# A change to a kernel

A Trainium2 kernel in Tile for eight cores. Each change is traced through the code before it is run; then its result is given, and at the end why.

## The inputs

From the reference program:

~~~python
D_MODEL = 2048
BATCH = 1
SEQ = 256
DEPTH = 2
HEAD_DIM = 128
FOX_HEADS = 8
DSA_HEADS = 8
IDX_HEADS = 16
IDX_DIM = 64
IDX_TOPK_MAX = 256
SWA_HEADS = 32
SWA_KV_HEADS = 4
SWA_HEAD_DIM = 64
SWA_WINDOW = 128
Q_BLOCK = 128
DSA_Q_BLOCK = 64
ROPE_THETA = 10000.0
EPS = 1e-6
NEG = -1e30
FOX_W = FOX_HEADS * HEAD_DIM
DSA_W = DSA_HEADS * HEAD_DIM
SWA_W = SWA_HEADS * SWA_HEAD_DIM
SWA_KV_W = SWA_KV_HEADS * SWA_HEAD_DIM
EVEN_SPLITS = [FOX_W, FOX_W, FOX_W, FOX_W, FOX_HEADS,
               DSA_W, DSA_W, DSA_W, DSA_W,
               IDX_HEADS * IDX_DIM, IDX_DIM, IDX_HEADS]
EVEN_IN = sum(EVEN_SPLITS)
ODD_SPLITS = [SWA_W, SWA_KV_W, SWA_KV_W, SWA_W]
ODD_IN = sum(ODD_SPLITS)
N_EVEN = (DEPTH + 1) // 2
N_ODD = DEPTH // 2
kernel_name = "hybrid_fox_dsa_swa_gated"
_drawn_inputs = setup_float32
def setup_float32(seed: int = 0) -> dict:
    key = jax.random.key(0)
    ks = jax.random.split(key, 13)
    nrm = lambda k, shape, s: jax.random.normal(k, shape, jnp.float32) * s
    gain = lambda k, shape: 1.0 + 0.02 * jax.random.normal(k, shape, jnp.float32)
    return {
        "x": nrm(ks[0], (BATCH, SEQ, D_MODEL), 1.0),
        "norm_even": gain(ks[1], (N_EVEN, D_MODEL)),
        "w_in_even": nrm(ks[2], (N_EVEN, D_MODEL, EVEN_IN), D_MODEL ** -0.5),
        "b_f_even": nrm(ks[3], (N_EVEN, FOX_HEADS), 0.1),
        "g_qk_fox": gain(ks[4], (N_EVEN, 2, HEAD_DIM)),
        "g_qk_dsa": gain(ks[5], (N_EVEN, 2, HEAD_DIM)),
        "g_kidx": gain(ks[6], (N_EVEN, IDX_DIM)),
        "w_out_even": nrm(ks[7], (N_EVEN, FOX_W + DSA_W, D_MODEL), (FOX_W + DSA_W) ** -0.5),
        "norm_odd": gain(ks[8], (N_ODD, D_MODEL)),
        "w_in_odd": nrm(ks[9], (N_ODD, D_MODEL, ODD_IN), D_MODEL ** -0.5),
        "g_qk_swa": gain(ks[10], (N_ODD, 2, SWA_HEAD_DIM)),
        "sinks": nrm(ks[11], (N_ODD, SWA_HEADS), 0.5),
        "w_out_odd": nrm(ks[12], (N_ODD, SWA_W, D_MODEL), SWA_W ** -0.5),
    }
def setup_float32(seed=0):
    import zlib
    import numpy as np
    out = dict(_drawn_inputs(seed))
    spreads = {}
    factors = {'norm_even': 3.835,
     'b_f_even': 4.288,
     'g_qk_fox': 8.0,
     'g_qk_dsa': 8.0,
     'g_kidx': 6.165,
     'norm_odd': 8.0,
     'g_qk_swa': 8.0,
     'sinks': 33.726}
    for name, (base, spread) in spreads.items():
        noise = np.random.default_rng([zlib.crc32(name.encode()), seed]).standard_normal(out[name].shape)
        drawn = base * np.exp(spread * noise) if base else spread * noise
        out[name] = __import__('jax').numpy.asarray(drawn.astype(out[name].dtype))
    for name, factor in factors.items():
        out[name] = (out[name] * factor).astype(out[name].dtype)
    return out
def setup_inputs():
    return {k: jnp.asarray(v).astype(jnp.bfloat16) for k, v in setup_float32(0).items()}
~~~

## The kernel

This version passes the check below. Parts that the changes do not touch are left out, as marked.

~~~python
import numpy as np
import ml_dtypes
import concourse.bass as bass
from concourse import mybir
F32 = mybir.dt.float32
F32R = mybir.dt.float32r
BF = mybir.dt.bfloat16
F16 = mybir.dt.float16
ALU = mybir.AluOpType
ACT = mybir.ActivationFunctionType
AX = mybir.AxisListType
EPS = 1e-6
NEG = -1e30
# ... lines 14 to 19 left out
def _consts():
# ... lines 21 to 35 left out
    causal = np.where(i[None, :] <= i[:, None], 0.0, NEG).astype(np.float32)
    win0 = np.where(i[None, :] > i[:, None], 0.0, NEG).astype(np.float32)
    for c in range(8):
# ... lines 39 to 49 left out
        perb.append(np.concatenate([win0, causal, ident * (1 - fox)], 1))
# ... lines 51 to 54 left out
def kernel(tc, ins, outs):
    nc = tc.nc
    V, S, G, T = nc.vector, nc.scalar, nc.gpsimd, nc.tensor
# ... lines 58 to 73 left out
    def after(d, src, why):
        tc.add_manual_dep(
            d.ins, src.ins.name,
            mybir.DependencyInfo(mybir.DependencyClass.Sync, mybir.DependencyReason.DATA),
            reason=why)
    from contextlib import ExitStack
    with ExitStack() as es:
        cp = es.enter_context(tc.sbuf_pool(name="cp", bufs=1))
        wk = es.enter_context(tc.sbuf_pool(name="wk", bufs=2))
        ps = es.enter_context(tc.psum_pool(name="ps", bufs=2))
        def acc(shape=(128, 512), dt=F32):
            return ps.tile(list(shape), dt, name="acc", tag="acc", bufs=4)
        def tp(shape, dt):
            return ps.tile(list(shape), dt, name="tp", tag="tp", bufs=2)
        def sp(shape, dt=F32):
            return ps.tile(list(shape), dt, name="sps", tag="s", bufs=2)
# ... lines 90 to 99 left out
        identB = cp.tile([128, 128], BF, name="identB")
        S.dma_start(out=identB[:], in_=d_ident[:, :])
        S.dma_start(out=gx[:], in_=ins["norm_even"][0].rearrange("(a b) -> a b", b=128))
# ... lines 103 to 108 left out
        def load_wi(c):
            sl = slice(c * 4, (c + 1) * 4)
# ... lines 111 to 138 left out
        yall = [cp.tile([128, 8, 2, 128], F16, name=f"yall{t}") for t in range(2)]
        xall = [[cp.tile([128, 8, 128], F16, name=f"xall{t}{m}") for m in range(2)] for t in range(2)]
        sall = [cp.tile([128, 8, 1], F32, name=f"sall{t}") for t in range(2)]
        y2a = cp.tile([128, 8, 2, 128], F16, name="y2a")
        y2b = [cp.tile([128, 8, 128], F16, name=f"y2b{j}") for j in range(2)]
        oall = [cp.tile([128, 8, 256], BF, name=f"oall{t}") for t in range(2)]
        cc = es.enter_context(tc.collective(
            replica_groups=groups, sems=17,
            shared_outs=[rq[:], rk[:], mrecv[:]] + [b[t][:] for b in (yall, xall[0], xall[1], sall, y2b, oall) for t in range(2)] + [y2a[:]]))
        sems = iter(cc.sems)
        def bcast(dst, src, **kw):
            s = next(sems)
            n = cc.remote_dma_broadcast_einops(dst, src, remote_sem=s, **kw)
            cc.wait_inc(s, n, acquire=[dst])
        def warm(dst, rhs, n):
            for _ in range(n):
                T.matmul(dst[:], lhsT=rhs[:, 0:128], rhs=rhs, start=True, stop=True)
# ... lines 156 to 166 left out
        onesH = cp.tile([128, 128], F16, name="onesH")
        G.memset(onesH[:], 1.0)
        neg1 = cp.tile([128, 4], F32, name="neg1")
        G.memset(neg1[:], -1.0)
        oneB = cp.tile([128, 2], BF, name="oneB")
        G.memset(oneB[:], 1.0)
        identH = cp.tile([128, 128], F16, name="identH")
        G.tensor_copy(out=identH[:], in_=identB[:])
        identF_t = cp.tile([128, 128], F32, name="identF")
        G.tensor_copy(out=identF_t[:], in_=identB[:])
        identF = identF_t[:]
        xh = cp.tile([128, 16, 256], F16, name="xh")
        xl = cp.tile([128, 16, 128], F16, name="xl", tag="shF")
# ... lines 180 to 182 left out
        xps = [acc((128, 4, 256), BF) for c in range(4)]
        def xtr(c):
            for j in range(4):
                for t in range(2):
                    T.transpose(xps[c][:, j, t * 128:(t + 1) * 128], x[c][:, t, j * 128:(j + 1) * 128], identB[:])
        xtr(0)
        gxp = sp([128, 16], BF)
        T.transpose(gxp[:], gx[:], identB[0:16, 0:16])
        gxT = cp.tile([128, 16], F32, name="gxT")
        V.tensor_copy(out=gxT[:], in_=gxp[:])
        for c in range(1, 4):
            xtr(c)
        def ssq(c, t):
            jk2 = wk.tile([128, 512], BF, name="jk2", bufs=1)
            V.tensor_tensor_reduce(out=jk2[:], in0=x[c][:, t, :], in1=x[c][:, t, :], scale=1.0, scalar=0.0,
                                   op0=ALU.mult, op1=ALU.add, accum_out=ssx[:, t, c:c + 1])
        def xevac(c):
            for j in range(4):
# ... lines 201 to 203 left out
                else:
                    S.activation(out=xr[c][:, j, :], in_=xps[c][:, j, :], func=ACT.Identity, scale=gxT[:, kt:kt + 1])
                if j % 2 == 1:
                    G.tensor_copy(out=xh[:, kt - 1:kt + 1, :], in_=xr[c][:, j - 1:j + 1, :])
# ... lines 208 to 223 left out
        for c in range(1, 4):
            for t in range(2):
                jk = wk.tile([128, 512], BF, name="jk", bufs=1)
                S.activation(out=jk[:], in_=x[c][:, t, :], func=ACT.Square, accum_out=ssx[:, t, c:c + 1])
        ownt = bass.ds((pid_t % 2) * 128, 128)
        u = sp([128, 256])
        uk = sp([128, 80])
# ... lines 231 to 238 left out
        V.tensor_tensor(out=gc[:, 0], in0=gki[:], in1=co64, op=ALU.mult)
        V.tensor_tensor(out=gc[:, 1, 0:32], in0=gki[:, 32:64], in1=so64[:, 0:32], op=ALU.mult)
        V.tensor_tensor(out=gc[:, 1, 32:64], in0=gki[:, 0:32], in1=so64[:, 32:64], op=ALU.mult)
        msx = cp.tile([128, 2], F32, name="msx")
        V.tensor_reduce(out=msx[:], in_=ssx[:], axis=AX.X, op=ALU.add)
        V.tensor_scalar(out=msx[:], in0=msx[:], scalar1=1.0 / 2048, scalar2=EPS, op0=ALU.mult, op1=ALU.add)
        epsx = cp.tile([128, 2], F32, name="epsx")
        V.tensor_scalar(out=epsx[:], in0=msx[:], scalar1=EPS, scalar2=None, op0=ALU.mult)
        epso = cp.tile([128, 1], F32, name="epso")
        V.tensor_copy(out=epso[:], in_=epsx[:, bass.ds(pid_v % 2, 1)])
# ... lines 249 to 253 left out
        G.memset(z[:, 256:384], 0.0)
        t2 = wk.tile([128, 4, 2, 32], F32, name="t2", bufs=1)
        uq = u[:, 0:256].rearrange("p (h f d) -> p h f d", h=4, f=2)
        V.tensor_tensor(out=z[:, 0:256].rearrange("p (h d) -> p h d", h=4), in0=u[:, 0:256].rearrange("p (h d) -> p h d", h=4),
                        in1=co64.unsqueeze(1).to_broadcast([128, 4, 64]), op=ALU.mult)
        for f in range(2):
            V.tensor_tensor(out=t2[:, :, f], in0=uq[:, :, 1 - f], in1=so64[:, 32 * f:32 * f + 32].unsqueeze(1).to_broadcast([128, 4, 32]), op=ALU.mult)
        rik = cp.tile([128, 1], F32, name="rik")
        jk3 = cp.tile([128, 64], F32, name="jk3")
        S.activation(out=jk3[:], in_=uk[:, 0:64], func=ACT.Square, accum_out=rik[:])
        V.tensor_copy(out=z[:, 256:260], in_=uk[:, bass.ds((pid_v // 2) * 4 + 64, 4)])
        V.tensor_tensor(out=z[:, 0:256], in0=z[:, 0:256], in1=t2[:].rearrange("p a b d -> p (a b d)"), op=ALU.add)
        S.activation(out=rik[:], in_=rik[:], func=ACT.Ln, scale=1.0 / 64, bias=epso[:])
        S.activation(out=rik[:], in_=rik[:], func=ACT.Exp, scale=-0.5)
        t3 = wk.tile([128, 2, 64], F32, name="t3", bufs=1)
        V.scalar_tensor_tensor(out=t3[:, 0], in0=uk[:, 0:64], scalar=rik[:], in1=gc[:, 0], op0=ALU.mult, op1=ALU.mult)
        V.scalar_tensor_tensor(out=t3[:, 1, 0:32], in0=uk[:, 32:64], scalar=rik[:], in1=gc[:, 1, 0:32], op0=ALU.mult, op1=ALU.mult)
        V.scalar_tensor_tensor(out=t3[:, 1, 32:64], in0=uk[:, 0:32], scalar=rik[:], in1=gc[:, 1, 32:64], op0=ALU.mult, op1=ALU.mult)
        V.tensor_tensor(out=zkb[:].rearrange("p (a d) -> p a d", a=2),
                        in0=t3[:, 0].unsqueeze(1).to_broadcast([128, 2, 64]),
                        in1=t3[:, 1].unsqueeze(1).to_broadcast([128, 2, 64]), op=ALU.add)
        payk = cp.tile([128, 32], F32, name="payk")
        rsx = cp.tile([128, 2], F32, name="rsx")
        S.activation(out=rsx[:], in_=msx[:], func=ACT.Ln)
        S.activation(out=rsx[:], in_=rsx[:], func=ACT.Exp, scale=-0.5)
        def idx_exchange():
            zp = sp([128, 3, 128])
            for b in range(3):
                T.transpose(zp[:, b], z[:, b * 128:(b + 1) * 128], identF)
            S.copy(out=pay[:], in_=zp[:])
            zk = sp([128, 128])
# ... lines 285 to 289 left out
        qk_ps = [acc() for t in range(2)]
        wrs = {}
        def conv(c):
            wr = wrs[c] = wk.tile([128, 2, 512], F32R, name="wr", bufs=4)
            if c in (0, 1, 2):
                G.tensor_copy(out=wr[:], in_=wqk[c])
            elif c in (3, 5, 7):
                V.tensor_copy(out=wr[:], in_=wqk[c])
            else:
                S.copy(out=wr[:], in_=wqk[c])
# ... lines 300 to 309 left out
        def tables1():
            G.tensor_scalar(out=gsl2[:].rearrange("p a b d -> p (a b d)"), in0=gqd[:], scalar1=f_dsa, scalar2=None, op0=ALU.mult)
            G.tensor_scalar(out=gsel[:], in0=gqf[:], scalar1=f_fox, scalar2=None, op0=ALU.mult)
            G.tensor_tensor(out=gsel[:], in0=gsel[:], in1=gsl2[:].rearrange("p a b d -> p (a b d)"), op=ALU.add)
            gs4 = gsel[:].rearrange("p (q f d) -> p q f d", q=2, f=2)
            for f in range(2):
                G.tensor_copy(out=gsl2[:, :, f], in_=gs4[:, :, 1 - f])
            for t in range(2):
                G.tensor_tensor(out=A1[:, t], in0=gsel[:].rearrange("p (q d) -> p q d", q=2),
                                in1=c128[:, t].unsqueeze(1).to_broadcast([128, 2, 128]), op=ALU.mult)
                G.tensor_tensor(out=B1[:, t], in0=gsl2[:].rearrange("p q f d -> p q (f d)"),
                                in1=s128[:, t].unsqueeze(1).to_broadcast([128, 2, 128]), op=ALU.mult)
# ... lines 322 to 329 left out
        for j in range(2):
            d = bulk(q3[:, :, j * 256:(j + 1) * 256], W1[:, 12:16, bass.ds(hoff + j * 1024, 256)])
            tc.add_manual_dep(
                d.ins, payk_copy.ins.name,
                mybir.DependencyInfo(mybir.DependencyClass.Sync, mybir.DependencyReason.DATA),
                reason="exchange first")
# ... lines 336 to 338 left out
        for c in range(2):
            sl = slice(c * 8, (c + 1) * 8)
# ... lines 341 to 347 left out
        cpb = cp.tile([128, 384], BF, name="cpb")
        ld(out=cpb[:], in_=d_perb[bass.ds(pid, 1), :, :].rearrange("a p f -> p (a f)"))
# ... lines 350 to 361 left out
        def load_w2(src):
            for c in range(4):
                sl = slice(c * 4, (c + 1) * 4)
                d = bulk(w2[c][:, :, 0:256], W2[:, sl, bass.ds(pid * 256, 256)], depth=4)
                if c == 0:
                    after(d, src, "mask first")
                for j in range(2):
                    bulk(w2[c][:, :, 256 + 64 * j:320 + 64 * j], W2[:, sl, bass.ds((pid // 2) * 64 + 2048 + 256 * j, 64)], depth=5)
        def load_wg2(src):
            for c in range(4):
                d = bulk(wg2[c][:], W2[:, c * 4:(c + 1) * 4, bass.ds(pid * 256 + 2560, 256)])
                if c == 0:
                    after(d, src, "exchange first")
        def load_woo(src):
            for c in range(4):
                d = bulk(woo[c][:], ins["w_out_odd"][0].rearrange("(kt p) n -> p kt n", p=128)[:, c * 4:(c + 1) * 4, :])
                if c == 0:
                    after(d, src, "exchange first")
        tables1()
        triuH = cp.tile([128, 128], F16, name="triuH")
        G.tensor_copy(out=triuH[:], in_=triu)
        bfF = cp.tile([128, 2], F32, name="bfF")
        G.tensor_copy(out=bfF[:], in_=bfb[:])
        win0, causal, fI = cpb[:, 0:128], cpb[:, 128:256], cpb[:, 256:384]
# ... lines 386 to 390 left out
        iwp = tp([128, 4], F32)
        T.matmul(iwp[:], lhsT=rq[0:4, 2].rearrange("p a b -> p (a b)"), rhs=identF[0:4, 0:4], start=True, stop=True)
        gop = tp([128, 2], BF)
        T.transpose(gop[:], go[:], identB[0:2, 0:2])
        lps = []
        for j in range(2):
            lp = sp([128, 2, 256])
# ... lines 398 to 405 left out
        V.tensor_copy(out=iws[:], in_=iwp[:])
        S.activation(out=absw[:], in_=iws[:], func=ACT.Abs)
        V.tensor_scalar(out=sgnw[:], in0=iws[:], scalar1=0.0, scalar2=2.0, op0=ALU.is_ge, op1=ALU.mult)
        V.tensor_scalar(out=sgnw[:], in0=sgnw[:], scalar1=-1.0, scalar2=None, op0=ALU.add)
        goT = cp.tile([128, 2], F32, name="goT")
        V.tensor_copy(out=goT[:], in_=gop[:])
        for pr in range(2):
            S.activation(out=rl[:, 0, pr], in_=lps[0][:, pr], func=ACT.Relu, scale=absw[:, 2 * pr:2 * pr + 1])
            V.tensor_scalar(out=rl[:, 1, pr], in0=lps[1][:, pr], scalar1=0.0, scalar2=iws[:, 2 * pr + 1:2 * pr + 2], op0=ALU.max, op1=ALU.mult)
        for pr in range(2):
            V.scalar_tensor_tensor(out=rl[:, 1, pr], in0=rl[:, 0, pr], scalar=sgnw[:, 2 * pr:2 * pr + 1], in1=rl[:, 1, pr],
                                   op0=ALU.mult, op1=ALU.add)
# ... lines 418 to 421 left out
        scp = sp([32, 256])
# ... lines 423 to 425 left out
        V.tensor_tensor(out=sc[:], in0=scp[:], in1=mown, op=ALU.add)
# ... lines 427 to 431 left out
        def qk_evac(t):
            un = uns[t] = wk.tile([128, 4, 128], F32, name="un")
            S.copy(out=un[:].rearrange("p h d -> p (h d)"), in_=qk_ps[t][:])
        def qk_norm(t):
            un = uns[t]
            r4 = wk.tile([128, 4], F32, name="r4")
            sq = wk.tile([128, 128], F32, name="sq")
            for h in range(4):
                S.activation(out=sq[:], in_=un[:, h], func=ACT.Square, accum_out=r4[:, h:h + 1])
            S.activation(out=r4[:], in_=r4[:], func=ACT.Ln, scale=1.0 / 128, bias=epsx[:, t:t + 1])
            S.activation(out=r4[:], in_=r4[:], func=ACT.Exp, scale=-0.5)
            r4s[t] = r4
        def qk_scale(t, E, q):
            ta, r4 = tas[t], r4s[t]
            hs = slice(2 * q, 2 * q + 2)
            if E is S:
                for h in (2 * q, 2 * q + 1):
                    S.activation(out=ta[:, h], in_=ta[:, h], func=ACT.Copy, scale=r4[:, h:h + 1])
            else:
                E.tensor_tensor(out=ta[:, hs], in0=ta[:, hs], in1=r4[:, hs].unsqueeze(2).to_broadcast([128, 2, 128]), op=ALU.mult)
        def qk_rope(t, E, qs=(0, 1)):
            un = uns[t]
            u4 = un[:].rearrange("p h (f d) -> p h f d", f=2)
            if qs[0] == 0:
                tbs[t] = (wk.tile([128, 4, 128], F32, name="t1_", bufs=1), wk.tile([128, 4, 2, 64], F32, name="tb", bufs=1))
                tas[t] = wk.tile([128, 4, 128], F32, name="ta")
            t1_, tb = tbs[t]
            ta = tas[t]
            for q in qs:
                hs = slice(2 * q, 2 * q + 2)
                E.tensor_tensor(out=t1_[:, hs], in0=un[:, hs], in1=A1[:, t, q].unsqueeze(1).to_broadcast([128, 2, 128]), op=ALU.mult)
                for f in range(2):
                    E.tensor_tensor(out=tb[:, hs, f], in0=u4[:, hs, 1 - f],
                                    in1=B1[:, t, q, 64 * f:64 * f + 64].unsqueeze(1).to_broadcast([128, 2, 64]), op=ALU.mult)
                E.tensor_tensor(out=ta[:, hs], in0=t1_[:, hs], in1=tb[:, hs].rearrange("p h f d -> p h (f d)"), op=ALU.add)
        def qk_tr(t):
            qp = tp([128, 4, 128], F32)
# ... lines 469 to 472 left out
            else:
                S.copy(out=qkT[t][:], in_=qp[:])
        vs = [cp.tile([128, 256], F16, name=f"vs{t}") for t in range(2)]
        lf = cp.tile([128, 2, 2], F32, name="lf")
        lfs = cp.tile([128, 2, 2, 2], F16, name="lfs")
        afs = cp.tile([128, 2, 2], F32, name="afs")
        vps = {}
        def vproj(t, lo, hi):
            if lo == 0:
                vps[t] = acc((128, 258))
# ... lines 483 to 485 left out
        def vevac(t):
            for h in range(2):
                S.activation(out=afs[:, t, h:h + 1], in_=vps[t][:, 256 + h:257 + h], func=ACT.Identity,
                             scale=rsx[:, t:t + 1], bias=bfF[:, h:h + 1])
            S.activation(out=vs[t][:], in_=vps[t][:, 0:256], func=ACT.Copy, scale=rsx[:, t:t + 1])
        ab = cp.tile([128, 2, 2], F32, name="ab")
        def forget_a():
            S.activation(out=ab[:], in_=afs[:], func=ACT.Abs)
            S.activation(out=ab[:], in_=ab[:], func=ACT.Exp, scale=-1.0)
            S.activation(out=ab[:], in_=ab[:], func=ACT.Ln, bias=1.0)
        def forget_b():
            G.tensor_scalar(out=lf[:], in0=afs[:], scalar1=0.0, scalar2=f_negc, op0=ALU.min, op1=ALU.mult)
            G.tensor_scalar(out=ab[:], in0=ab[:], scalar1=f_negc, scalar2=None, op0=ALU.mult)
            G.tensor_tensor(out=lf[:], in0=lf[:], in1=ab[:], op=ALU.subtract)
            G.tensor_scalar(out=lf[:], in0=lf[:], scalar1=60000.0, scalar2=None, op0=ALU.min)
            G.tensor_copy(out=lfs[:, 0], in_=lf[:])
            G.tensor_tensor(out=lfs[:, 1], in0=lf[:], in1=lfs[:, 0], op=ALU.subtract)
        gates, gps = {}, {}
        def gproj(t, lo, hi):
            if lo == 0:
                gps[t] = acc((128, 256))
# ... lines 507 to 510 left out
        def silu_a(key, src, rs):
            sg = sgs[key] = wk.tile([128, 256], F32, name="sg")
            V.tensor_scalar(out=sg[:], in0=src, scalar1=rs, scalar2=-40.0, op0=ALU.mult, op1=ALU.max)
            S.activation(out=sg[:], in_=sg[:], func=ACT.Exp, scale=-1.0)
            S.activation(out=sg[:], in_=sg[:], func=ACT.Ln, bias=1.0)
            S.activation(out=sg[:], in_=sg[:], func=ACT.Exp, scale=-1.0)
        def silu_b(key, src, rs):
            g_ = gates[key] = wk.tile([128, 256], F32, name="gate")
            sg = sgs[key]
            V.scalar_tensor_tensor(out=g_[:], in0=src, scalar=rs, in1=sg[:], op0=ALU.mult, op1=ALU.mult)
        Sps = {}
        def scores1(t, part=0, hs=(0, 1)):
            n = 128 * (t + 1)
            if part == 0 and 0 in hs:
                Sps[t] = acc((128, 2, n))
            s_ = Sps[t]
            kt = part
            for h in hs:
                o = s_[:, h, kt * 128:(kt + 1) * 128]
                T.matmul(o, lhsT=qkT[t][:, h], rhs=qkT[kt][:, 2 + h], start=(kt == 0 and h == 0), stop=False)
                if kt == t:
                    T.matmul(o, lhsT=identB[:], rhs=causal, start=False, stop=False)
                for p in range(2):
                    l0 = lfs[:, p, 0, h:h + 1].to_broadcast([128, 128])
                    if kt == 0:
                        T.matmul(o, lhsT=l0, rhs=triuH[:], start=False, stop=False)
                    else:
                        T.matmul(o, lhsT=l0, rhs=onesH[:], start=False, stop=False)
                        T.matmul(o, lhsT=lfs[:, p, 1, h:h + 1].to_broadcast([128, 128]), rhs=triuH[:], start=False, stop=False)
        def mask1(t):
            for h in range(2):
                T.matmul(Sps[t][:, h], lhsT=fI, rhs=mrecv[:, t, 0:128 * (t + 1)], start=False, stop=(h == 1))
        Pts = {}
        def softmax1(t):
            n = 128 * (t + 1)
            Pt = Pts[t] = wk.tile([128, 2, 256], F16, name="Pt")
            mx = wk.tile([128, 2], F32, name="mx")
            den = Pts[t, "d"] = wk.tile([128, 2], F32, name="den")
            V.tensor_reduce(out=mx[:], in_=Sps[t][:], axis=AX.X, op=ALU.max)
            V.tensor_scalar(out=mx[:], in0=mx[:], scalar1=-(128.0 ** -0.5), scalar2=None, op0=ALU.mult)
            for h in range(2):
                S.activation(out=Pt[:, h, 0:n], in_=Sps[t][:, h], func=ACT.Exp, scale=128.0 ** -0.5, bias=mx[:, h:h + 1], accum_out=den[:, h:h + 1])
        def ptr1(t):
            PTp = tp([128, 2, 2, 128], F16)
            PT = Pts[t, "T"] = wk.tile([128, 2, 2, 128], F16, name="PT")
            for h in range(2):
                for kt in range(t + 1):
                    T.transpose(PTp[:, h, kt], Pts[t][:, h, kt * 128:(kt + 1) * 128], identH[:])
            V.tensor_copy(out=PT[:, :, 0:t + 1], in_=PTp[:, :, 0:t + 1])
# ... lines 560 to 568 stand in the diff
            for h in range(2):
# ... lines 570 to 576 stand in the diff
        def send_y(y, dst, name):
            yT = tp([128, 2, 128], F16)
            for m in range(2):
                T.transpose(yT[:, m], y[:, m * 128:(m + 1) * 128], identH[:])
            ypay = cp.tile([128, 2, 128], F16, name=name)
            c = V.tensor_copy(out=ypay[:], in_=yT[:])
            bcast(dst[:], ypay[:], repeat="R p h q -> S p R h q")
            return c
        x1h, ops1 = {}, {}
        def outproj1(t, m):
            op = ops1[t, m] = acc((128, 128))
            T.matmul(op[:], lhsT=xo[:, t, m * 128:(m + 1) * 128], rhs=identB[:], start=True, stop=False)
            for kt in range(16):
                T.matmul(op[:], lhsT=woe[kt // 4][:, kt % 4, m * 128:(m + 1) * 128], rhs=yall[t][:, kt // 2, kt % 2, :],
                         start=False, stop=(kt == 15))
        def send_x1(t, m):
            op = ops1[t, m]
            xpay = cp.tile([128, 128], F16, name=f"xpay{t}{m}")
            xp = V.tensor_scalar(out=xpay[:], in0=op[:], scalar1=goT[:, m:m + 1], scalar2=None, op0=ALU.mult)
            bcast(xall[t][m][:], xpay[:], repeat="R p f -> S p R f")
            if m == 0:
                x1h[t, "s"] = wk.tile([128, 2, 128], BF, name="x1s")
                x1h[t] = cp.tile([128, 2, 128], F16, name=f"x1h{t}")
            S.activation(out=x1h[t, "s"][:, m], in_=op[:], func=ACT.Square)
            S.copy(out=x1h[t][:, m], in_=op[:])
            return xp
        def send_s1(t):
            x1s = x1h[t, "s"]
            qp = sp([128, 1])
# ... lines 606 to 608 left out
            V.tensor_copy(out=spay[:], in_=qp[:])
            bcast(sall[t][:], spay[:], repeat="R p f -> S p R f")
        qT2 = [cp.tile([128, 2, 128], F16, name=f"qT2{t}") for t in range(2)]
        kT2 = cp.tile([128, 256], F16, name="kT2")
        v2 = [cp.tile([128, 64], F16, name=f"v2{t}") for t in range(2)]
        st2 = [{}, {}]
        def qkv2(t, m, lo=0, hi=8):
            d = st2[t]
            if m == 0 and lo == 0:
                d["up"] = acc((128, 384))
            for r in range(lo, hi):
                kt = 2 * r + m
                T.matmul(d["up"][:], lhsT=xall[t][m][:, r], rhs=w2[kt // 4][:, kt % 4, :],
                         start=(kt == 0), stop=(kt == 15))
        def rstd2(t):
            d = st2[t]
            ms = wk.tile([128, 1], F32, name="ms")
            V.tensor_reduce(out=ms[:], in_=sall[t][:, :, 0], axis=AX.X, op=ALU.add)
            V.tensor_scalar(out=ms[:], in0=ms[:], scalar1=1.0 / 2048, scalar2=EPS, op0=ALU.mult, op1=ALU.add)
            e64 = d["eps64"] = wk.tile([128, 1], F32, name="eps64")
            V.tensor_scalar(out=e64[:], in0=ms[:], scalar1=64.0 * EPS, scalar2=None, op0=ALU.mult)
            rs2 = d["rs"] = wk.tile([128, 1], F32, name="rs2")
            S.activation(out=rs2[:], in_=ms[:], func=ACT.Ln)
            S.activation(out=rs2[:], in_=rs2[:], func=ACT.Exp, scale=-0.5)
# ... lines 633 to 639 stand in the diff
            r5 = d["r"] = wk.tile([128, 5], F32, name="r5")
            if t == 0:
                sq = wk.tile([128, 64], F32, name="sq2")
                for h in (4, 0, 1, 2, 3):
                    S.activation(out=sq[:], in_=up[:, 64 * h:64 * h + 64], func=ACT.Square, accum_out=r5[:, h:h + 1])
                post2r(t)
            else:
                sq = d["sq"] = wk.tile([128, 5, 64], F32, name="sq5", tag="t2", bufs=1)
                u5 = up[:, 0:320].rearrange("p (h d) -> p h d", h=5)
                G.tensor_tensor(out=sq[:], in0=u5, in1=u5, op=ALU.mult)
        def post2r(t):
            d = st2[t]
            r5 = d["r"]
            if t == 1:
                V.tensor_reduce(out=r5[:], in_=d["sq"][:], axis=AX.X, op=ALU.add)
            S.activation(out=r5[:], in_=r5[:], func=ACT.Ln, bias=d["eps64"][:])
            S.activation(out=r5[:], in_=r5[:], func=ACT.Exp, scale=-0.5)
        def post2v(t):
            d = st2[t]
            up = d["ups"]
            u5 = up[:, 0:320].rearrange("p (h f d) -> p h f d", h=5, f=2)
            ta = d["ta"] = wk.tile([128, 320], F32, name="ta2")
            tb = d["tb"] = wk.tile([128, 5, 2, 32], F32, name="tb2")
            zz = d["zz"] = wk.tile([128, 384], F16, name="zz")
            V.tensor_tensor(out=ta[:], in0=up[:, 0:320], in1=A2[:, t].rearrange("p h d -> p (h d)"), op=ALU.mult)
# ... lines 665 to 671 stand in the diff
            V.tensor_tensor(out=zz[:, 0:256].rearrange("p (m j d) -> p j m d", m=2, j=2),
                            in0=ta[:, 0:256].rearrange("p (j m d) -> p j m d", j=2, m=2),
                            in1=tbf[:, 0:256].rearrange("p (j m d) -> p j m d", j=2, m=2), op=ALU.add)
        def post2k(t):
            d = st2[t]
            V.tensor_scalar(out=d["zz"][:, 256:384].rearrange("p (a d) -> p a d", a=2),
                            in0=d["ta"][:, 256:320].unsqueeze(1).to_broadcast([128, 2, 64]),
                            scalar1=d["r"][:, 4:5], scalar2=8.0, op0=ALU.mult, op1=ALU.mult)
        def post2b(t):
            d = st2[t]
            up = d["ups"]
            S.activation(out=v2[t][:], in_=up[:, 320:384], func=ACT.Copy, scale=d["rs"][:])
        def gate2(t, m, lo=0, hi=8):
            d = st2[t]
            if m == 0 and lo == 0:
                d["gp"] = acc((128, 256))
            for r in range(lo, hi):
                kt = 2 * r + m
                T.matmul(d["gp"][:], lhsT=xall[t][m][:, r], rhs=wg2[kt // 4][:, kt % 4, :],
                         start=(kt == 0), stop=(kt == 15))
        def tr2p(t):
            d = st2[t]
            zp = d["zp"] = tp([128, 3, 128], F16)
            for m in (0, 1, 2):
                T.transpose(zp[:, m], d["zz"][:, m * 128:(m + 1) * 128], identH[:])
        def tr2v(t):
            zp = st2[t]["zp"]
            V.tensor_copy(out=qT2[t][:], in_=zp[:, 0:2])
            V.tensor_copy(out=kT2[:, t * 128:(t + 1) * 128], in_=zp[:, 2])
# ... lines 701 to 740 stand in the diff
        def ptr2(t, j):
            d = st2[t]
            if j == 0:
                d["PT"] = wk.tile([128, 4, 2, 128], F16, name="PT2", tag="wr", bufs=4)
            PTp = d["PTp", j] = tp([128, 2, 2, 128], F16)
            for m in range(2):
                for kt in range(t + 1):
                    T.transpose(PTp[:, m, kt], d["P"][:, 2 * j + m, kt * 128:(kt + 1) * 128], identH[:])
        def ptr2v(t, j, E=None):
            d = st2[t]
            PTp = d["PTp", j]
            dst = d["PT"][:, 2 * j:2 * j + 2, 0:t + 1]
            if E is S:
                S.copy(out=dst, in_=PTp[:, :, 0:t + 1])
            else:
                V.tensor_copy(out=dst, in_=PTp[:, :, 0:t + 1])
        def norm2(t, j):
            d = st2[t]
# ... lines 759 to 766 stand in the diff
            for m in range(2):
                for kt in range(t + 1):
                    T.matmul(Op[:, m * 64:m * 64 + 64], lhsT=d["PT"][:, 2 * j + m, kt], rhs=v2[kt][:], start=(kt == 0), stop=(kt == t))
        def pv2v(t, j):
# ... lines 771 to 777 stand in the diff
        def send_y2(j):
            yT = tp([128, 128], F16)
            T.transpose(yT[:], st2[1]["y"][:, 128 * j:128 * j + 128], identH[:])
            yp = cp.tile([128, 128], F16, name=f"y2q{j}")
            c = V.tensor_copy(out=yp[:], in_=yT[:])
            bcast(y2b[j][:], yp[:], repeat="R p q -> S p R q")
            return c
        def gate_a(t):
            d = st2[t]
            xg = d["xg"] = wk.tile([128, 256], F32, name="xg", tag="t2", bufs=1)
            sg = d["sg"] = wk.tile([128, 256], F32, name="sg")
            V.tensor_scalar(out=xg[:], in0=d["gp"][:], scalar1=d["rs"][:], scalar2=None, op0=ALU.mult)
            V.tensor_scalar(out=sg[:], in0=xg[:], scalar1=-40.0, scalar2=None, op0=ALU.max)
            S.activation(out=sg[:], in_=sg[:], func=ACT.Exp, scale=-1.0)
            S.activation(out=sg[:], in_=sg[:], func=ACT.Ln, bias=1.0)
# ... lines 793 to 806 stand in the diff
            if lo == 0:
                d["fp"] = acc((128, 256))
                for m in range(2):
                    T.matmul(d["fp"][:, m * 128:(m + 1) * 128], lhsT=x1h[0][:, m], rhs=identH[:], start=(m == 0), stop=False)
            for kt in range(lo, hi):
                T.matmul(d["fp"][:], lhsT=y2a[:, kt // 2, kt % 2, :], rhs=woo[kt // 4][:, kt % 4, :], start=False, stop=(kt == 15))
        def send_o0():
# ... lines 814 to 822 stand in the diff
                d["fp", c] = acc((128, 128))
                T.matmul(d["fp", c][:], lhsT=x1h[1][:, c], rhs=identH[:], start=True, stop=False)
            for r in range(8):
                kt = 2 * r + j
                T.matmul(d["fp", c][:], lhsT=y2b[j][:, r, :], rhs=woo[kt // 4][:, kt % 4, c * 128:(c + 1) * 128],
                         start=False, stop=(j == 1 and r == 7))
        def send_o1(c):
            opay = cp.tile([128, 128], BF, name=f"opay1{c}")
            V.tensor_copy(out=opay[:], in_=st2[1]["fp", c][:])
            bcast(oall[1][:, :, c * 128:(c + 1) * 128], opay[:], repeat="R p f -> S p R f")
        w2 = [cp.tile([128, 4, 384], BF, name=f"w2{c}", tag=f"shG{c}") for c in range(4)]
        wg2 = [cp.tile([128, 4, 256], BF, name=f"wg2{c}", tag=f"shB{c}") for c in range(4)]
        qk_evac(0)
        qk_rope(0, G)
        qk_norm(0)
        qk_evac(1)
        vproj(0, 0, 16)
        vevac(0)
        qk_scale(0, S, 0)
        vproj(1, 0, 16)
        vevac(1)
        forget_a()
        qk_scale(0, S, 1)
        qk_norm(1)
        gproj(0, 0, 16)
        for r in range(8):
            m8 = wk.tile([32, 8], F32, name="m8")
# ... lines 850 to 874 left out
        for f in range(2):
            G.tensor_copy(out=gw2[:, :, f], in_=g5[:, :, 1 - f])
        A2 = cp.tile([128, 2, 5, 64], F32, name="A2", tag="shE0")
        B2 = cp.tile([128, 2, 5, 64], F32, name="B2", tag="shE1")
        for t in range(2):
            for q, hs in ((0, slice(0, 4)), (1, slice(4, 5))):
                n = hs.stop - hs.start
                for dst, gg, tab in ((A2, gsw[:, 64 * q:64 * q + 64], c64[:, t]),
                                     (B2, gw2[:, q].rearrange("p f d -> p (f d)"), s64[:, t])):
                    G.tensor_tensor(out=dst[:, t, hs], in0=gg.unsqueeze(1).to_broadcast([128, n, 64]),
                                    in1=tab.unsqueeze(1).to_broadcast([128, n, 64]), op=ALU.mult)
        nsink = cp.tile([128, 4], F32, name="nsink")
        G.tensor_scalar(out=nsink[:], in0=snk[:], scalar1=-1.0, scalar2=None, op0=ALU.mult)
        sinkF = cp.tile([128, 4], F32, name="sinkF")
        G.tensor_copy(out=sinkF[:], in_=snk[:])
# ... lines 890 to 900 left out
        send_x1(0, 0)
        ptr1(1)
        norm1(1)
        outproj1(0, 1)
        send_x1(0, 1)
        pv1(1)
        send_y1(1)
        wrhs = yall[0][:].rearrange("p r h q -> p (r h q)")[:, 0:512]
        qkv2(0, 0)
        gate2(0, 0)
        qkv2(0, 1, 0, 4)
        outproj1(1, 0)
        send_s1(0)
        send_x1(1, 0)
        outproj1(1, 1)
        load_woo(send_x1(1, 1))
        qkv2(0, 1, 4, 8)
        rstd2(0)
        send_s1(1)
        post2a(0)
        post2s(0)
        post2v(0)
        gate2(0, 1)
# ... lines 924 to 983 stand in the diff
        send_o1(0)
        final1(1, 1)
        send_o1(1)
        nc.sync.dma_start(out=out[128:256, :].rearrange("p (r f) -> p r f", r=8), in_=oall[1][:])
~~~

## The check

Each version is built for the chip and then run in the instruction-level simulator with its race detector on. The run must end, and the outputs must be finite and agree with the reference within bounds. A version can fail by a data race, a semaphore race, a deadlock, NaN or inf, wrong values, a read of memory that it has not written, or a refusal by the build. The simulator fills memory that was never written with NaN and refuses most reads of bytes that still belong to an earlier tile. Tile gives a tile its slot at its first write; tiles of one tag take their slots in the order in which the code first writes them, while other ready work may be reordered; a deadlock over slots is found when the kernel is built. The race detector takes semaphore waits and drains, with what follows from them, as order. Queue order serves between TensorE's matmuls and transposes, except in the row-tile case below; on another engine it does not order a compute instruction's write after an earlier compute instruction's read, whatever the distance. It also counts as data races, when nothing orders them, two engines on one PSUM bank and 32-partition quadrant, reads included; two matmuls from different row tiles of one tiling mode into one bank and quadrant; and two Pool instructions in which different Q7 cores both read or both write the same 16 partitions, the cores being counted from each operand's start partition. A wait on an engine's compute instruction covers its earlier compute instructions. Most reads of SBUF or PSUM bytes last written under another tensor's name are refused, padding included.

## Change 1, to the kernel above

~~~diff
--- before.py
+++ after.py
@@ -560,9 +560,6 @@
         def norm1(t):
             den = Pts[t, "d"]
             V.reciprocal(out=den[:], in_=den[:])
-            g_ = gates[t]
-            V.tensor_tensor(out=g_[:].rearrange("p (h d) -> p h d", h=2), in0=g_[:].rearrange("p (h d) -> p h d", h=2),
-                            in1=den[:].unsqueeze(2).to_broadcast([128, 2, 128]), op=ALU.mult)
         def pv1(t):
             PT = Pts[t, "T"]
             Op = sp([128, 256])
@@ -570,7 +567,10 @@
                 for kt in range(t + 1):
                     T.matmul(Op[:, h * 128:(h + 1) * 128], lhsT=PT[:, h, kt], rhs=vs[kt][:, h * 128:(h + 1) * 128], start=(kt == 0), stop=(kt == t))
             y = wk.tile([128, 256], F16, name="y")
-            V.tensor_tensor(out=y[:], in0=Op[:], in1=gates[t][:], op=ALU.mult)
+            den = Pts[t, "d"]
+            for h in range(2):
+                hs = slice(h * 128, h * 128 + 128)
+                V.scalar_tensor_tensor(out=y[:, hs], in0=Op[:, hs], scalar=den[:, h:h + 1], in1=gates[t][:, hs], op0=ALU.mult, op1=ALU.mult)
             Pts[t, "y"] = y
         def send_y1(t):
             return send_y(Pts[t, "y"], yall[t], f"ypay{t}")
@@ -633,7 +633,7 @@
         def post2a(t):
             d = st2[t]
             up = d["ups"] = wk.tile([128, 384], F32, name="up_s")
-            S.copy(out=up[:], in_=d["up"][:]) if t == 0 else V.tensor_copy(out=up[:], in_=d["up"][:])
+            S.copy(out=up[:], in_=d["up"][:])
         def post2s(t):
             d = st2[t]
             up = d["ups"]
@@ -665,7 +665,6 @@
             for f in range(2):
                 V.tensor_tensor(out=tb[:, :, f], in0=u5[:, :, 1 - f], in1=B2[:, t, :, 32 * f:32 * f + 32], op=ALU.mult)
             if t == 1:
-                norm20()
                 post2r(t)
             tbf = tb[:].rearrange("p h f d -> p (h f d)")
             V.tensor_tensor(out=ta[:, 256:320], in0=ta[:, 256:320], in1=tbf[:, 256:320], op=ALU.add)
@@ -701,40 +700,85 @@
         def tr2(t):
             tr2p(t)
             tr2v(t)
+        def sbias0():
+            S0 = st2[0]["S"] = sp([128, 4, 128])
+            T.matmul(S0[:], lhsT=identB[:], rhs=causal.unsqueeze(1).to_broadcast([128, 4, 128]), start=True, stop=False)
+        def scores0():
+            S0 = st2[0]["S"]
+            for j in range(2):
+                for m in range(2):
+                    T.matmul(S0[:, 2 * j + m], lhsT=qT2[0][64 * j:64 * j + 64, m, :], rhs=kT2[64 * j:64 * j + 64, 0:128],
+                             start=False, stop=(j == 1 and m == 1))
+        def soft0v():
+            d = st2[0]
+            mx = d["mx"] = wk.tile([128, 4], F32, name="mx4", bufs=1)
+            V.tensor_reduce(out=mx[:], in_=d["S"][:], axis=AX.X, op=ALU.max)
+            V.tensor_tensor(out=mx[:], in0=mx[:], in1=d["r"][:, 0:4], op=ALU.mult)
+            V.scalar_tensor_tensor(out=mx[:], in0=mx[:], scalar=-1.0, in1=nsink[:], op0=ALU.mult, op1=ALU.min)
+            esk = d["esk"] = wk.tile([128, 4], F32, name="esk4", bufs=1)
+            V.tensor_tensor(out=esk[:], in0=sinkF[:], in1=mx[:], op=ALU.add)
+            d["P"] = wk.tile([128, 4, 128], F16, name="P20", tag="wr", bufs=4)
+            d["den"] = wk.tile([128, 4], F32, name="den4", bufs=1)
+        def soft0s(hs):
+            d = st2[0]
+            for hh in hs:
+                S.activation(out=d["P"][:, hh], in_=d["S"][:, hh], func=ACT.Exp, scale=d["r"][:, hh:hh + 1], bias=d["mx"][:, hh:hh + 1],
+                             accum_out=d["den"][:, hh:hh + 1])
+            if 3 in hs:
+                S.activation(out=d["esk"][:], in_=d["esk"][:], func=ACT.Exp)
+        def ptr0():
+            d = st2[0]
+            PT = d["PT"] = wk.tile([128, 4, 128], F16, name="PT20", tag="wr", bufs=4)
+            PTp = tp([128, 4, 128], F16)
+            for hh in range(4):
+                T.transpose(PTp[:, hh], d["P"][:, hh], identH[:])
+            S.copy(out=PT[:], in_=PTp[:])
+        def norm0():
+            d = st2[0]
+            den = d["den"]
+            V.tensor_tensor(out=den[:], in0=den[:], in1=d["esk"][:], op=ALU.add)
+            V.reciprocal(out=den[:], in_=den[:])
+            g_ = gates[2][:].rearrange("p (h d) -> p h d", h=4)
+            G.tensor_tensor(out=g_, in0=g_, in1=den[:].unsqueeze(2).to_broadcast([128, 4, 64]), op=ALU.mult)
+        def pv0p():
+            d = st2[0]
+            Op = d["O"] = sp([128, 256])
+            for hh in range(4):
+                T.matmul(Op[:, hh * 64:hh * 64 + 64], lhsT=d["PT"][:, hh], rhs=v2[0][:], start=True, stop=True)
+        def pv0v():
+            d = st2[0]
+            d["y"] = wk.tile([128, 256], F16, name="y")
+            V.tensor_tensor(out=d["y"][:], in0=d["O"][:], in1=gates[2][:], op=ALU.mult)
         def sbias2(t):
-            d = st2[t]
-            n = 128 * (t + 1)
-            S2 = d["S"] = [(acc if t else sp)([128, 2, n])[:] for j in range(2)]
-            bsl = causal if t == 0 else cpb[:, 0:256]
+            S2 = st2[t]["S"] = [acc((128, 2, 256)) for j in range(2)]
             for j in range(2):
-                T.matmul(S2[j], lhsT=identB[:], rhs=bsl.unsqueeze(1).to_broadcast([128, 2, n]), start=True, stop=False)
+                T.matmul(S2[j][:], lhsT=identB[:], rhs=cpb[:, 0:256].unsqueeze(1).to_broadcast([128, 2, 256]), start=True, stop=False)
         def scores2(t):
-            n = 128 * (t + 1)
             S2 = st2[t]["S"]
             for j in range(2):
                 for m in range(2):
-                    T.matmul(S2[j][:, m], lhsT=qT2[t][64 * j:64 * j + 64, m, :], rhs=kT2[64 * j:64 * j + 64, 0:n],
+                    T.matmul(S2[j][:, m], lhsT=qT2[t][64 * j:64 * j + 64, m, :], rhs=kT2[64 * j:64 * j + 64, 0:256],
                              start=False, stop=(m == 1))
-        def soft2v(t, j):
+        def soft2v(t, j, fill=lambda: None):
             d = st2[t]
             r5 = d["r"]
             if j == 0:
                 d["P"] = wk.tile([128, 4, 256], F16, name="P2", tag="wr", bufs=4)
             mx = d["mx", j] = wk.tile([128, 2], F32, name="mx2", bufs=4)
             hs = slice(2 * j, 2 * j + 2)
-            V.tensor_reduce(out=mx[:], in_=d["S"][j], axis=AX.X, op=ALU.max)
+            V.tensor_reduce(out=mx[:], in_=d["S"][j][:], axis=AX.X, op=ALU.max)
             V.tensor_tensor(out=mx[:], in0=mx[:], in1=r5[:, hs], op=ALU.mult)
             V.scalar_tensor_tensor(out=mx[:], in0=mx[:], scalar=-1.0, in1=nsink[:, hs], op0=ALU.mult, op1=ALU.min)
+            fill()
             esk = d["esk", j] = wk.tile([128, 2], F32, name="esk", bufs=4)
             V.tensor_tensor(out=esk[:], in0=sinkF[:, hs], in1=mx[:], op=ALU.add)
         def soft2s(t, j):
             d = st2[t]
-            n = 128 * (t + 1)
             r5, P2, mx = d["r"], d["P"], d["mx", j]
             den = d["den", j] = wk.tile([128, 2], F32, name="den2", bufs=4)
             for m in range(2):
                 hh = 2 * j + m
-                S.activation(out=P2[:, hh, 0:n], in_=d["S"][j][:, m], func=ACT.Exp, scale=r5[:, hh:hh + 1], bias=mx[:, m:m + 1],
+                S.activation(out=P2[:, hh], in_=d["S"][j][:, m], func=ACT.Exp, scale=r5[:, hh:hh + 1], bias=mx[:, m:m + 1],
                              accum_out=den[:, m:m + 1])
             esk = d["esk", j]
             S.activation(out=esk[:], in_=esk[:], func=ACT.Exp)
@@ -759,8 +803,6 @@
             den = d["den", j]
             V.tensor_tensor(out=den[:], in0=den[:], in1=d["esk", j][:], op=ALU.add)
             V.reciprocal(out=den[:], in_=den[:])
-            g_ = gates[2 + t][:, 128 * j:128 * j + 128].rearrange("p (h d) -> p h d", h=2)
-            V.tensor_tensor(out=g_, in0=g_, in1=den[:].unsqueeze(2).to_broadcast([128, 2, 64]), op=ALU.mult)
         def pv2p(t, j):
             d = st2[t]
             Op = d["O", j] = sp([128, 128])
@@ -771,7 +813,10 @@
             d = st2[t]
             if j == 0:
                 d["y"] = wk.tile([128, 256], F16, name="y")
-            V.tensor_tensor(out=d["y"][:, 128 * j:128 * j + 128], in0=d["O", j][:], in1=gates[2 + t][:, 128 * j:128 * j + 128], op=ALU.mult)
+            for m in range(2):
+                hs = slice(128 * j + 64 * m, 128 * j + 64 * m + 64)
+                V.scalar_tensor_tensor(out=d["y"][:, hs], in0=d["O", j][:, 64 * m:64 * m + 64], scalar=d["den", j][:, m:m + 1],
+                                       in1=gates[2 + t][:, hs], op0=ALU.mult, op1=ALU.mult)
         def pv2(t, j):
             pv2p(t, j)
             pv2v(t, j)
@@ -793,14 +838,6 @@
             S.activation(out=sg[:], in_=sg[:], func=ACT.Exp, scale=-1.0)
             g_ = gates[2 + t] = wk.tile([128, 256], F32, name="gate")
             G.tensor_tensor(out=g_[:], in0=xg[:], in1=sg[:], op=ALU.mult)
-        def norm20():
-            d = st2[0]
-            den = wk.tile([128, 4], F32, name="den4", bufs=1)
-            for j in range(2):
-                V.tensor_tensor(out=den[:, 2 * j:2 * j + 2], in0=d["den", j][:], in1=d["esk", j][:], op=ALU.add)
-            V.reciprocal(out=den[:], in_=den[:])
-            g_ = gates[2][:].rearrange("p (h d) -> p h d", h=4)
-            G.tensor_tensor(out=g_, in0=g_, in1=den[:].unsqueeze(2).to_broadcast([128, 4, 64]), op=ALU.mult)
         out = outs[0][0]
         def final0(lo, hi):
             d = st2[0]
@@ -814,9 +851,9 @@
             opay = cp.tile([128, 256], BF, name="opay0")
             V.tensor_copy(out=opay[:], in_=st2[0]["fp"][:])
             bcast(oall[0][:], opay[:], repeat="R p f -> S p R f")
-        def store0(src):
+        def store0():
             d = nc.sync.dma_start(out=out[0:128, :].rearrange("p (r f) -> p r f", r=8), in_=oall[0][:])
-            after(d, src, "exchange first")
+            return d
         def final1(c, j):
             d = st2[1]
             if j == 0:
@@ -924,60 +961,53 @@
         gate_a(0)
         post2k(0)
         post2b(0)
+        rstd2(1)
         qkv2(1, 0)
-        sbias2(0)
+        sbias0()
         tr2(0)
         qkv2(1, 1, 0, 3)
-        scores2(0)
+        scores0()
         qkv2(1, 1, 3, 8)
-        soft2v(0, 0)
-        soft2s(0, 0)
-        soft2v(0, 1)
-        soft2s(0, 1)
-        rstd2(1)
         post2a(1)
         post2s(1)
+        soft0v()
+        soft0s((0, 1, 2))
         gate2(1, 0)
-        ptr2(0, 0)
-        ptr2v(0, 0, S)
-        ptr2(0, 1)
-        ptr2v(0, 1, S)
+        gate2(1, 1)
         post2v(1)
-        gate2(1, 1, 0, 4)
-        pv2p(0, 0)
-        pv2p(0, 1)
+        soft0s((3,))
+        post2k(1)
         sbias2(1)
-        gate2(1, 1, 4, 8)
-        post2k(1)
         tr2p(1)
-        pv2v(0, 0)
-        pv2v(0, 1)
+        post2b(1)
+        ptr0()
+        gate_a(1)
         tr2v(1)
-        send_y(st2[0]["y"], y2a, "y2p0")
-        post2b(1)
-        gate_a(1)
+        norm0()
         scores2(1)
-        soft2v(1, 0)
+        pv0p()
+        soft2v(1, 0, pv0v)
         soft2s(1, 0)
-        soft2v(1, 1)
+        soft2v(1, 1, lambda: send_y(st2[0]["y"], y2a, "y2p0"))
         soft2s(1, 1)
         wps = acc()
-        warm(wps, wrhs, 6)
-        final0(0, 10)
+        warm(wps, wrhs, 7)
         ptr2(1, 0)
         ptr2v(1, 0)
         norm2(1, 0)
-        final0(10, 16)
+        warm(wps, wrhs, 2)
         pv2(1, 0)
-        send_o0()
         ptr2(1, 1)
         ptr2v(1, 1)
         send_y2(0)
         norm2(1, 1)
-        warm(wps, wrhs, 1)
+        final0(0, 6)
         pv2(1, 1)
-        warm(wps, wrhs, 2)
-        store0(send_y2(1))
+        final0(6, 12)
+        send_y2(1)
+        final0(12, 16)
+        send_o0()
+        store0()
         final1(0, 0)
         final1(1, 0)
         final1(0, 1)
~~~

### Trace

1. Hunks in order.
 - `norm1`/`pv1`: the product of gate and `den` leaves `norm1`; `pv1` uses two `scalar_tensor_tensor` with `den[:, h:h+1]` as scalar.
 - `post2a`: the PSUM copy runs on ScalarE for both t.
 - `post2v`: the call of `norm20()` goes.
 - New `sbias0`, `scores0`, `soft0v`, `soft0s`, `ptr0`, `norm0`, `pv0p`, `pv0v`: t=0 attention with one `S0` tile [128,4,128] F32 of tag "s", new `P20`/`PT20` of tag "wr", and `mx4`, `esk4`, `den4`.
 - `sbias2`/`scores2`/`soft2v`/`soft2s`: fixed to 256 keys, two `acc` tiles.
 - `norm2`/`pv2v`: `den` moves to the output step.
 - `norm20` removed; `store0` loses its manual dependency.
 - The main sequence is reordered; the warm counts change and `final0` is cut at 6 and 12.

2. `pv1`. Are the operands legal? `in0=Op[:, hs]` is the only PSUM tensor; `gates[t]` and `den` are SBUF, all start at partition 0, and the output is SBUF F16. `den[:, h:h + 1]` is [128,1] F32 written by `accum_out` and inverted by `V.reciprocal` in `norm1`. For h=0 columns 0..127, for h=1 columns 128..255: the same product as before. `norm1(1)` precedes `pv1(1)` in the printed sequence; the t=0 calls are in lines left out.

3. `post2a` on ScalarE reads PSUM `d["up"]` and writes SBUF F32, which is legal. Removing `norm20()` from `post2v` removes the gate product for t=0; `norm0` does it again, after `gate_a(0)` made `gates[2]` and before `pv0v` reads it. Every one of these accesses goes through Tile's tracked tiles, so their RAW waits are generated.

4. Is the size of `S0` legal? 4*128*4 = 2048 bytes, exactly one bank. `sbias0` writes all 512 columns with `start=True`, so the bits of the whole bank are cleared and then set in four quadrants. The four score matmuls have `start=False` and add to 128 columns each. The accumulation arithmetic is right: head 2j+m gets the causal bias plus its score.

5. Which part of the array do the four matmuls of `scores0` use?
 `T.matmul(S0[:, 2 * j + m], lhsT=qT2[0][64 * j:64 * j + 64, m, :], rhs=kT2[64 * j:64 * j + 64, 0:128], ...)`.
 - First trip, j=0 m=0: SBUF partitions 0..63, a row tile starting at row 0, out columns 0..127 of `S0`.
 - j=0 m=1: row 0, columns 128..255.
 - j=1 m=0: SBUF partitions 64..127, row tile starting at row 64, columns 256..383.
 - j=1 m=1: row 64, columns 384..511.
 All four have K=64, M=128, so they share one tiling mode and write all four 32-partition quadrants of the same bank.

6. Does anything order trip 2 (row 0) before trip 3 (row 64)? The old code had `S2[j]`, one tile per j, hence one bank per row tile. Now both row tiles share `S0`. TensorE queue order is the candidate. The Trainium skill's PSUM page says different row tiles cannot access one bank at the same time and that software must synchronise them; it measured the collision error or wrong sums for two such writes in one bank and quadrant. The TensorE page says matmuls from distinct row groups run concurrently, starting a few ns apart. Queue order does not serve across row tiles in the check either.

7. Could Tile put a wait there? Two TensorE instructions get queue order only, which is not enough for two row tiles of one tiling mode in one bank and quadrant: each row tile needs its own PSUM tile, or a wait or an explicit drain must stand between them. No manual dependency is added in `scores0`, and the code puts no other engine's instruction between trips 2 and 3: both read `qT2[0]` and `kT2`, already written by `tr2v(0)`, and both write `S0`, already written by `sbias0`. Any wait on `tr2v` precedes the first of them. Disjoint columns do not help, since the rule goes by bank and quadrant. This is a data race.

8. Does `scores2(1)` have the same fault? `S2[j]` is `acc((128, 2, 256))`, 2048 bytes each, so j=0 and j=1 are in two banks. Clean. `sbias0` and `sbias2` matmuls use K=128, the full array, thus not another row tile of the 64-row mode.

9. Could the build stop earlier on a slot cycle? Tag "s", bufs 2: `qp` of `send_s1(1)`, `S0`, `d["O"]`, then the two `pv2p` tiles. `O` takes the slot of `qp`, released by the `spay` copy; the next takes that of `S0`, released by `soft0s((3,))`, earlier in code. No cycle.
 Tag "wr", bufs 4: `P20`, `PT20`, `P2`, `PT2` replace four tiles of the same count; 1024 to 2048 bytes fit under the 4096-byte `wr`.
 Tag "acc", bufs 4: up(1), gp(1), S2[0], S2[1]; `wps` then needs up(1), released by `post2a(1)`; `fp` needs gp(1), released by `gate_a(1)`, which stands before. The two `final1` tiles take the S2 slots, read last by `soft2s`.
 Tag "tp": zp(0), zp(1), `PTp` of `ptr0`, each released by `tr2v(0)`, `tr2v(1)`, and the `S.copy`. No cycle.
 Tag "t2", bufs 1: xg(0), `sq5`, xg(1); `post2r(1)` inside `post2v(1)` reads `sq5` before `gate_a(1)`.

10. New reads: `soft0s` writes `den` columns 0..3 and `P20` heads 0..3 before `ptr0` and `norm0` read; `esk4` is written in `soft0v` and exponentiated with head 3. `st2[0]["r"]` comes from `post2s(0)`. `norm0`'s `G.tensor_tensor` has only SBUF operands, so GpSimd may run it. `soft2v`'s `fill` runs `pv0v` before `send_y` is called in the second fill: `y` exists. Broadcast calls keep their number, so `sems` still suffices.

11. `store0()` without `after`: the store reads `oall[0]`, whose wait is `cc.wait_inc(s, n, acquire=[dst])` in `send_o0`, just before. The removed edge only ordered traffic.

12. Weighing: one fault found, certain in the code order, in `scores0`: row tile 0 and row tile 64 both write the bank of `S0` with nothing between them. The build should succeed, and the arithmetic is right when serial, so the forecast is that the race detector reports a PSUM conflict in `scores0` before any output is compared.

Verdict before the run: it fails with a data race (chance of passing: 5 in 100).

### Result

The version failed with a data race.

~~~text
concourse.bass_interp.WorkerRaceCondition: Worker process crashed during simulation: 3 (exit code 1), 7 (exit code 1)
Worker 3 raised bass_rust.PsumBankConflict: PSUM bank conflict (core 2): PE WRITE(sps_1083) and the earlier PE WRITE(sps_1083) both use PSUM bank 5, partitions 0-31, and nothing orders them: the earlier instruction is PE instruction #707 and engine PE is only synchronized with PE instructions through #697. PSUM collision: two Tensor Engine matmuls from different row tiles (stationary operands at SBUF partitions 0 and 64, tiling mode 64x128) write the same PSUM bank quadrant (partitions 0-127 and 0-127) without ordering. The PE array runs different row tiles of one tiling mode concurrently; on  [cut]
Prior Instruction I-1095 :  PE Matmult out=[dt.float32@sps_1083_set+128:[[512, 128], [1, 128]]] in=[dt.float16@kT2_554_set:[[256, 64], [1, 128]], dt.float16@qT20_552_set+128:[[256, 64], [1, 128]]] start_tensor_calc=False stop_tensor_calc=False tile_size=(64, 128) tile_position=(0, 0) ldweights=False  layer=timed_kernel
Current Instruction I-1096 :  PE Matmult out=[dt.float32@sps_1083_set+256:[[512, 128], [1, 128]]] in=[dt.float16@kT2_554_set+16384:[[256, 64], [1, 128]], dt.float16@qT20_552_set+16384:[[256, 64], [1, 128]]] start_tensor_calc=False stop_tensor_calc=False tile_size=(64, 128) tile_position=(64, 0) ldweights=False  layer=timed_kernel
Prior Instruction Traceback:
File "kernel.py", line 969, in kernel
scores0()
File "kernel.py", line 710, in scores0
T.matmul(S0[:, 2 * j + m], lhsT=qT2[0][64 * j:64 * j + 64, m, :], rhs=kT2[64 * j:64 * j + 64, 0:128],
~~~

## Trying a fix

Steps 5 to 7 found this fault. `sps_1083` is `S0`; I-1095 is trip j=0, m=1 at tile position (64-row mode) (0, 0), and I-1096 is trip j=1, m=0 at (64, 0). Both write bank 5. The message's tail is cut. Each j needs its own bank.

~~~diff
--- before.py
+++ after.py
@@ -702,16 +702,18 @@
             tr2v(t)
         def sbias0():
-            S0 = st2[0]["S"] = sp([128, 4, 128])
-            T.matmul(S0[:], lhsT=identB[:], rhs=causal.unsqueeze(1).to_broadcast([128, 4, 128]), start=True, stop=False)
+            S0 = st2[0]["S"] = [sp([128, 2, 128]) for j in range(2)]
+            for j in range(2):
+                T.matmul(S0[j][:], lhsT=identB[:], rhs=causal.unsqueeze(1).to_broadcast([128, 2, 128]), start=True, stop=False)
         def scores0():
             S0 = st2[0]["S"]
             for j in range(2):
                 for m in range(2):
-                    T.matmul(S0[:, 2 * j + m], lhsT=qT2[0][64 * j:64 * j + 64, m, :], rhs=kT2[64 * j:64 * j + 64, 0:128],
-                             start=False, stop=(j == 1 and m == 1))
+                    T.matmul(S0[j][:, m], lhsT=qT2[0][64 * j:64 * j + 64, m, :], rhs=kT2[64 * j:64 * j + 64, 0:128],
+                             start=False, stop=(m == 1))
         def soft0v():
             d = st2[0]
             mx = d["mx"] = wk.tile([128, 4], F32, name="mx4", bufs=1)
-            V.tensor_reduce(out=mx[:], in_=d["S"][:], axis=AX.X, op=ALU.max)
+            for j in range(2):
+                V.tensor_reduce(out=mx[:, 2 * j:2 * j + 2], in_=d["S"][j][:], axis=AX.X, op=ALU.max)
             V.tensor_tensor(out=mx[:], in0=mx[:], in1=d["r"][:, 0:4], op=ALU.mult)
             V.scalar_tensor_tensor(out=mx[:], in0=mx[:], scalar=-1.0, in1=nsink[:], op0=ALU.mult, op1=ALU.min)
@@ -723,5 +725,5 @@
             d = st2[0]
             for hh in hs:
-                S.activation(out=d["P"][:, hh], in_=d["S"][:, hh], func=ACT.Exp, scale=d["r"][:, hh:hh + 1], bias=d["mx"][:, hh:hh + 1],
+                S.activation(out=d["P"][:, hh], in_=d["S"][hh // 2][:, hh % 2], func=ACT.Exp, scale=d["r"][:, hh:hh + 1], bias=d["mx"][:, hh:hh + 1],
                              accum_out=d["den"][:, hh:hh + 1])
             if 3 in hs:
~~~

The two live score tiles lie in different banks, so row tiles 0 and 64 no longer meet. Tag "s" keeps two buffers: the score tiles follow the two `qp` tiles, `O` then waits for heads 0 and 1, and the next output tile for head 3. All those reads stand earlier, so no cycle forms. The eight-bank total stays. A second fault hidden in the reordered tail is the remaining risk, and looks small. Chance of passing: 88 in 100.

The patched version passed the check.

The run confirms that one score tile per `j` cures the conflict and that the reordered rest builds, ends and gives right values; the patched version was not run on a chip. No wait was added. A wait that orders the two row tiles would also have removed the race, so a bank for each `j` is one cure and not the only one. The patch gives up the single bias matmul and the single max reduction of the change, now two each, and holds both tag "s" slots for the scores. `scores2` already had separate tiles, so no other printed place needs mending.

## Why change 1 failed

The rule stands in the message and in the Trainium skill's PSUM page: row tiles of one tiling mode may run together, so neither queue order nor disjoint columns separate their writes to one bank and quadrant. Before the change, `S2[j]` gave each `j` its own bank. The hazard is real on the chip: the skill reports error 1004 from 4 fp32 columns per matmul, and these write 128.

The trace in hindsight. The forecast before the first run was right, and steps 5 to 7 decided it. The build doubt of step 9 is settled: the failing version was built and simulated as far as `scores0`. Its slot account for tag "s" with one score tile was not run further; in the patched version `d["O"]` takes the slot of the first score tile instead of that of `qp`, and that passed. The code after `scores0` is otherwise the same, except that `soft0v` and `soft0s` read two score tiles. Step 2 left the t=0 calls to unprinted lines. No second fault showed.

To carry over. When a change merges several TensorE outputs into one PSUM tile, check whether the stationary operands start at different partitions (here 0 and 64): two row tiles of one tiling mode that write the same 32-partition quadrants need separate banks, or a wait or an explicit drain that orders one after the other; disjoint columns do not help.
